# A change to a kernel

A Trainium2 kernel in Tile. Each change is traced through the code before it is run; then its result is given, and at the end why.

## The inputs

From the reference program:

~~~python
D_MODEL = 2048
BATCH = 1
SEQ = 256
DEPTH = 1
MEM_LEN = 256
D_MIX = 2 * D_MODEL
GM_WIDTH = D_MODEL // 2 * 2 // 2 * 2 // 2
GM_WIDTH = D_MIX // 2
GM_GROUPS = 4
GM_CHUNK = 128
SSM_WIDTH = D_MIX - GM_WIDTH
SSM_HEADDIM = 64
SSM_HEADS = SSM_WIDTH // SSM_HEADDIM
SSM_GROUPS = 8
SSM_STATE = 128
SSM_CONV = 4
SSM_CHUNK = 128
SSM_CONV_CH = SSM_WIDTH + 2 * SSM_GROUPS * SSM_STATE
IN_COLS = 2 * GM_WIDTH + SSM_WIDTH + SSM_CONV_CH + SSM_HEADS
XA_HEADS = 4
XA_HEADDIM = D_MODEL // XA_HEADS
D_FF = 5632
EPS = 1e-6
kernel_name = "hybrid_gmlp_ssd_macaron_memxattn"
_drawn_inputs = setup_inputs
def setup_inputs(seed: int = 0) -> dict:
    key = jax.random.key(seed)
    ks = jax.random.split(key, 32)
    f32 = jnp.float32
    def nrm(k, shape, scale):
        return jax.random.normal(k, shape, f32) * scale
    def gain(k, shape):
        return 1.0 + 0.1 * jax.random.normal(k, shape, f32)
    L = DEPTH
    dt0 = jnp.exp(jax.random.uniform(ks[12], (L, SSM_HEADS), f32) * (np.log(0.1) - np.log(0.001)) + np.log(0.001))
    dt_bias = dt0 + jnp.log(-jnp.expm1(-dt0))
    return {
        "x": nrm(ks[0], (BATCH, SEQ, D_MODEL), 1.0),
        "mem": nrm(ks[1], (BATCH, MEM_LEN, D_MODEL), 1.0),
        "ffn1_norm": gain(ks[2], (L, D_MODEL)),
        "ffn1_w_gu": nrm(ks[3], (L, D_MODEL, 2 * D_FF), D_MODEL ** -0.5),
        "ffn1_w_down": nrm(ks[4], (L, D_FF, D_MODEL), D_FF ** -0.5),
        "mix_norm": gain(ks[5], (L, D_MODEL)),
        "w_in": nrm(ks[6], (L, D_MODEL, IN_COLS), D_MODEL ** -0.5),
        "gm_v_norm": gain(ks[7], (L, GM_WIDTH)),
        "gm_w_s": nrm(ks[8], (L, GM_GROUPS, GM_CHUNK, GM_CHUNK), GM_CHUNK ** -0.5),
        "gm_b_s": gain(ks[9], (L, GM_GROUPS, GM_CHUNK)),
        "ssm_conv_w": nrm(ks[10], (L, SSM_CONV, SSM_CONV_CH), SSM_CONV ** -0.5),
        "ssm_conv_b": nrm(ks[11], (L, SSM_CONV_CH), 0.02),
        "ssm_dt_bias": dt_bias,
        "ssm_a_log": jnp.log(jax.random.uniform(ks[13], (L, SSM_HEADS), f32, 1.0, 16.0)),
        "ssm_d": gain(ks[14], (L, SSM_HEADS)),
        "ssm_norm": gain(ks[15], (L, SSM_WIDTH)),
        "w_out": nrm(ks[16], (L, D_MIX, D_MODEL), D_MIX ** -0.5),
        "xa_norm": gain(ks[17], (L, D_MODEL)),
        "mem_norm": gain(ks[18], (L, D_MODEL)),
        "xa_w_q": nrm(ks[19], (L, D_MODEL, D_MODEL), D_MODEL ** -0.5),
        "xa_w_kv": nrm(ks[20], (L, D_MODEL, 2 * D_MODEL), D_MODEL ** -0.5),
        "xa_w_o": nrm(ks[21], (L, D_MODEL, D_MODEL), D_MODEL ** -0.5),
        "ffn2_norm": gain(ks[22], (L, D_MODEL)),
        "ffn2_w_gu": nrm(ks[23], (L, D_MODEL, 2 * D_FF), D_MODEL ** -0.5),
        "ffn2_w_down": nrm(ks[24], (L, D_FF, D_MODEL), D_FF ** -0.5),
        "final_norm": gain(ks[25], (D_MODEL,)),
    }
def setup_inputs(seed=0):
    import zlib
    import numpy as np
    out = dict(_drawn_inputs(seed))
    spreads = {}
    factors = {'ssm_conv_b': 3.972, 'xa_norm': 7.312, 'mem_norm': 5.096, 'ffn2_norm': 6.719}
    for name, (base, spread) in spreads.items():
        noise = np.random.default_rng([zlib.crc32(name.encode()), seed]).standard_normal(out[name].shape)
        drawn = base * np.exp(spread * noise) if base else spread * noise
        out[name] = __import__('jax').numpy.asarray(drawn.astype(out[name].dtype))
    for name, factor in factors.items():
        out[name] = (out[name] * factor).astype(out[name].dtype)
    return out
~~~

## The kernel

This version passes the check below. Parts that the changes do not touch are left out, as marked.

~~~python
from contextlib import ExitStack
import concourse.bass as bass
import concourse.tile as tile
from concourse import mybir
from concourse.masks import make_identity
from concourse._compat import with_exitstack
F32 = mybir.dt.float32
F32R = mybir.dt.float32r
AF = mybir.ActivationFunctionType
ALU = mybir.AluOpType
AX = mybir.AxisListType
PSUM = bass.MemoryType.PSUM
DRAM = bass.MemoryType.DRAM
P = 128
D = 2048
S = 256
NT = S // P
DFF = 5632
GM = 2048
SSM = 2048
# ... lines 21 to 25 left out
XH = 4
XD = D // XH
EPS = 1e-6
BIG = 3.0e38
NC = 512
KG = 4
KP = 2
LOG1P_TERMS = 9
C_FFN1, C_MIX, C_SSM, C_XA, C_MEM, C_FFN2 = (16 * i for i in range(6))
# ... lines 35 to 39 left out
def hybrid_layer(ctx: ExitStack, tc: tile.TileContext, x, mem, w_gu1, w_dn1, w_in, w_s, w_out,
# ... lines 41 to 43 left out
    wraw = ctx.enter_context(tc.tile_pool(name="wraw", bufs=3))
    whigh = ctx.enter_context(tc.tile_pool(name="whigh", bufs=3))
    wlow = ctx.enter_context(tc.tile_pool(name="wlow", bufs=2))
    wsum = ctx.enter_context(tc.tile_pool(name="wsum", bufs=1))
    wshigh = ctx.enter_context(tc.tile_pool(name="wshigh", bufs=1))
    wslow = ctx.enter_context(tc.tile_pool(name="wslow", bufs=1))
    big = ctx.enter_context(tc.tile_pool(name="big", bufs=12))
    tmp = ctx.enter_context(tc.tile_pool(name="tmp", bufs=6))
    small = ctx.enter_context(tc.tile_pool(name="small", bufs=2))
    mm = ctx.enter_context(tc.tile_pool(name="mm", bufs=8, space=PSUM))
    dram = ctx.enter_context(tc.tile_pool(name="dram", bufs=1, space=DRAM))
    steps, put_off = [0], []
    def pe(ins):
        return tc.keep_in_program_order(ins)
    def matmul(out, lhsT, rhs, start=False, stop=False):
        return pe(nc.tensor.matmul(out, lhsT=lhsT, rhs=rhs, start=start, stop=stop))
    def transpose(out, in_, identity):
        return pe(nc.tensor.transpose(out=out, in_=in_, identity=identity))
    def later(fn, by=1):
        put_off.append((steps[0] + by, len(put_off), fn))
# ... lines 64 to 69 left out
    def slot(shape, dtype, name):
        return big.tile(shape, dtype, name=name, tag="slot")
    def half_k(dtype, name):
        return tmp.tile([P, NC], dtype, name=name, tag="t2k")
    def side(name):
# ... lines 75 to 82 stand in the diff
    rowb = const.tile([P, 3, HEADS], F32, name="rowb")
    nc.gpsimd.dma_start(out=rowb, in_=rows.rearrange("(o r) h -> o r h", o=1).broadcast_to([P, 3, HEADS]))
    ident = const.tile([P, P], F32, name="ident")
    make_identity(nc, ident)
    ones = const.tile([P, P], F32, name="ones")
# ... lines 88 to 91 left out
    nc.gpsimd.tensor_tensor(out=pair, in0=ident[:2 * HEADS, :HEADS], in1=ident[:2 * HEADS, HEADS:2 * HEADS], op=ALU.add)
    PLAIN = {(0, 0): 0, (0, 1): 1, (1, 0): 2, (1, 1): 3}
    FOR_SUMS = {(0, 0): 0, (1, 0): 1, (1, 1): 2, (0, 1): 3}
    def load(w, r0, cs, at, fine=False):
        raw = wraw.tile([P, 2 * KP, NC], F32, name="raw")
        rows = w[r0:r0 + KP * P, :]
        if at is PLAIN and cs[1] == cs[0] + NC:
            nc.sync.dma_start(out=raw.rearrange("p (k j) n -> p k j n", j=2), in_=rows[:, cs[0]:cs[0] + 2 * NC].rearrange(
                "(k p) (j n) -> p k j n", p=P, j=2))
            return raw
        if fine:
            for (k, j), b in at.items():
                nc.sync.dma_start(out=raw[:, b, :], in_=rows[k * P:(k + 1) * P, cs[j]:cs[j] + NC])
            return raw
        for j, c in enumerate(cs):
            b, e = at[0, j], at[1, j]
            src = rows[:, c:c + NC]
            if e > b:
                nc.sync.dma_start(out=raw[:, b:e + 1:e - b, :], in_=src.rearrange("(k p) n -> p k n", p=P))
                continue
# ... lines 112 to 117 stand in the diff
        return t
    def low(pool, x, hi, n):
        t = pool.tile([P, 2 * KP, NC], F32R, name="lo")
        nc.vector.tensor_tensor(out=t[:, :n], in0=x[:, :n], in1=hi[:, :n].bitcast(F32), op=ALU.subtract)
        return t
    def split(raw, fine=False):
        if not fine:
            hi = high(whigh, raw, 2 * KP)
            return hi, low(wlow, raw, hi, 2 * KP)
        hi = whigh.tile([P, 2 * KP, NC], F32R, name="hi")
        lo = wlow.tile([P, 2 * KP, NC], F32R, name="lo")
        for b in range(2 * KP):
            nc.scalar.copy(out=hi[:, b], in_=raw[:, b])
            nc.vector.tensor_tensor(out=lo[:, b], in0=raw[:, b], in1=hi[:, b].bitcast(F32), op=ALU.subtract)
        return hi, lo
    def split_sums(raw):
        t = wsum.tile([P, 4, NC], F32, name="sum")
        nc.vector.tensor_tensor(out=t[:, 0:2], in0=raw[:, 0:3:2], in1=raw[:, 3:4].broadcast_to([P, 2, NC]), op=ALU.add)
        nc.vector.tensor_tensor(out=t[:, 2], in0=t[:, 0], in1=raw[:, 2], op=ALU.add)
        nc.vector.tensor_tensor(out=t[:, 3], in0=t[:, 2], in1=raw[:, 1], op=ALU.add)
        hi = high(whigh, raw, 3)
        lo = low(wlow, raw, hi, 3)
# ... lines 140 to 142 left out
    ready = {}
    def proj_tok(w, r0, xts, cs, evac, kts=D // P):
        n = kts // KP
        ps = {}
        for i in range(n):
            hi, lo = split(load(w, r0 + i * KP * P, cs, PLAIN))
            order = [(t, k) for k in range(KP) for t in range(NT)]
            if i in (0, n - 1):
                order.sort()
            for t, k in order:
                if t not in ps:
                    ps[t] = [side("acc") for _ in range(2)]
                kt = i * KP + k
                xt = xts[kt // KG][:, kt % KG, :]
                xh, xl = xt[:, t * P:(t + 1) * P], xt[:, S + t * P:S + (t + 1) * P]
                first, last = kt == 0, kt == n * KP - 1
                for j in range(2):
                    matmul(ps[t][j], xh, hi[:, 2 * k + j], start=first)
                    matmul(ps[t][j], xh, lo[:, 2 * k + j])
                for j in range(2):
                    matmul(ps[t][j], xl, hi[:, 2 * k + j], stop=last)
# ... lines 164 to 173 stand in the diff
        s_at = [m for m, i in enumerate(order) if kinds[i] == "S"]
        c_at = [m for m, i in enumerate(order) if kinds[i] == "C"]
        banks = {}
        def product(name, pairs, stop):
            start = name not in banks
            if start:
                banks[name] = side("acc")
            seq = [x for ah, al, bh, bl in pairs for x in ((ah, bh), (ah, bl), (al, bh))]
            for m, (a, b) in enumerate(seq):
                matmul(banks[name], a, b, start=start and m == 0, stop=stop and m == len(seq) - 1)
        for m, i in enumerate(order):
            end = m == n - 1
            key = (id(w), r0, i, cs)
            sums = kinds[i] == "S"
            raw = ready.pop(key) if key in ready else load(w, r0 + i * KP * P, cs, FOR_SUMS if sums else PLAIN)
            if sums:
                parts = split_sums(raw)
                x = xps[i]
                names = ["m1", "m2", "m3", "m6", "m5", "m7", "m4"]
                if m == s_at[-1]:
                    names = ["m1", "m6", "m5", "m7", "m2", "m3", "m4"]
                for name in names:
                    f, b = {**SOWN, **SHARED}[name]
                    product(name, [(x[:, 0, f], x[:, 1, f], *parts[b])],
                            m == s_at[-1] if name in SHARED else end)
# ... lines 199 to 216 stand in the diff
                    if a == len(turns) // 2 - 1:
                        step(shut=s_at[0] <= m < s_at[-1], of=0.5)
                step(shut=s_at[0] - 1 < m < s_at[-1], of=0.5)
                continue
            step(shut=s_at[0] - 1 < m < s_at[-1])
    def proj_feat(w, xts, n0):
        ps = [side("acc").rearrange("p (c s) -> p c s", c=2) for _ in range(2)]
        for i in range(D // P // (2 * KP)):
            raw = wraw.tile([P, 2 * KP, NC], F32, name="raw")
            nc.sync.dma_start(out=raw, in_=w[2 * i * KP * P:2 * (i + 1) * KP * P, n0:n0 + NC].rearrange(
                "(k p) n -> p k n", p=P))
# ... lines 228 to 241 stand in the diff
        junk = half_k(F32, "junk")
        nc.scalar.activation(junk, src, AF.Square, accum_out=ss)
    def rstd_of(ss, name):
        n = ss.shape[1]
        r = small.tile([P, n], F32, name=f"rstd_{name}", bufs=1)
        ms = small.tile([P, n], F32, name="ms")
        nc.vector.tensor_reduce(out=ms, in_=ss, axis=AX.X, op=ALU.add)
        nc.vector.tensor_scalar(out=ms, in0=ms, scalar1=1.0 / D, scalar2=EPS, op0=ALU.mult, op1=ALU.add)
        nc.gpsimd.tensor_tensor(out=r, in0=ms, in1=neghalf[:, :n], op=ALU.pow)
        return r
    def to_operand(srcs, dst, q, c0=None, of=None):
        of = q if of is None else of
        ps = side("tpose").rearrange("p (k s) -> p k s", k=2)
        for k in range(2):
            for t in range(NT):
                transpose(out=ps[:, k, t * P:(t + 1) * P],
                          in_=srcs[t][:, (of + k) * P:(of + k + 1) * P], identity=ident)
        if c0 is None:
            hi = nc.scalar.copy(out=dst[:, q:q + 2, :S], in_=ps)
            lo = nc.vector.tensor_tensor(out=dst[:, q:q + 2, S:], in0=ps,
                                         in1=dst[:, q:q + 2, :S].bitcast(F32), op=ALU.subtract)
        else:
            for k in range(2):
                sc = col[:, c0 + of + k:c0 + of + k + 1]
                hi = nc.scalar.activation(dst[:, q + k, :S], ps[:, k, :], AF.Copy, scale=sc)
                lo = nc.vector.scalar_tensor_tensor(out=dst[:, q + k, S:], in0=ps[:, k, :], scalar=sc,
                                                    in1=dst[:, q + k, :S].bitcast(F32),
                                                    op0=ALU.mult, op1=ALU.subtract)
        return hi.ins, lo.ins
    def operand_later(srcs, to, name, c0=None, by=1):
        def half(q):
            if q == 0:
                to.append(slot([P, KG, 2 * S], F32R, name))
            return to_operand(srcs, to[at], q, c0)
        at = len(to) + sum(1 for o in owed if o is to)
        owed.append(to)
        def first():
            owed.remove(to)
            assert len(to) == at
            half(0)
            later(lambda: half(2), by=0)
# ... lines 283 to 318 stand in the diff
                                             op=ALU.subtract)
            return hi.ins, lo.ins
        def later(self, srcs, c0=None, by=1):
            for q in (0, 2):
                later(lambda q=q: self.add(srcs, q, c0), by)
    class Normed:
        def __init__(self, name, c0, kinds=None):
            self.name, self.c0 = name, c0
            self.xts = [] if kinds is None else Pieces(kinds, f"xp_{name}")
            self.ss = small.tile([P, NT, 4], F32, name=f"ss_{name}", bufs=1)
        def chunk(self, n, by=1):
            srcs = [h[n][:, t, :] for t in range(NT)]
            if isinstance(self.xts, Pieces):
                for i in (2 * n, 2 * n + 1):
                    later(lambda i=i: self.xts.put(i, srcs, i % 2 * KP, self.c0 + n * KG),
                          {4: 1, 6: 1.5, 5: 2.5, 7: 3}.get(i, by))
                later(lambda: self.stats(n), 3)
            else:
                operand_later(srcs, self.xts, f"xt_{self.name}{n}", self.c0 + n * KG, by)
                self.stats(n)
        def stats(self, n):
            for t in range(NT):
# ... lines 341 to 379 stand in the diff
                        total(g, ps, g, ALU.subtract if t else ALU.add)
                        nc.scalar.activation(g, g, AF.Silu, scale=nrm.rstd[:, t:t + 1])
                        return
                    total(u, ps, u)
                    nc.vector.scalar_tensor_tensor(out=g, in0=u, scalar=nrm.rstd[:, t:t + 1], in1=g,
                                                   op0=ALU.mult, op1=ALU.mult)
                    gs.append(g)
                if c == 0:
                    proj_sum(w_gu, 0, nrm.xts, FIRST_KINDS, (c * NC, DFF + c * NC), mid, evac, FIRST, fine)
# ... lines 389 to 429 stand in the diff
        n1.xts.put(i, [h[n][:, t, :] for t in range(NT)], q, n1.c0 + n * KG)
    idle = const.tile([P, S], F32, name="idle")
    nc.vector.memset(idle, 0.0)
    def keep_busy(n):
# ... lines 434 to 448 stand in the diff
    rstd_b, upper, lim = misc[:, 1536:1792], misc[:, 1792:1920], misc[:, 1920:2048]
    misc2 = wshigh.tile([P, 4, NC], F32, name="hi").rearrange("p a n -> p (a n)")
    nc.gpsimd.memset(upper, 1.0)
    nc.gpsimd.affine_select(out=upper, in_=upper, pattern=[[1, P]], compare_op=ALU.is_ge, fill=0.0,
                            base=0, channel_multiplier=-1)
# ... lines 454 to 456 left out
    U0, V0, Z0, X0, B0, DT0 = 0, GM, 2 * GM, 2 * GM + SSM, 2 * GM + 2 * SSM, 2 * GM + 2 * SSM + 2048
    rstd = nx.rstd
    def spread_rstd():
        rb_ps = side("rb")
        for t in range(NT):
            diag = half_k(F32, "diag")
            nc.vector.tensor_scalar(out=diag[:, :P], in0=ident, scalar1=rstd[:, t:t + 1], scalar2=None, op0=ALU.mult)
            matmul(rb_ps[:, t * P:(t + 1) * P], ones, diag[:, :P], start=True, stop=True)
        nc.scalar.copy(out=rstd_b, in_=rb_ps[:, :S])
    later(spread_rstd, by=3)
# ... lines 467 to 470 left out
    turn = [0]
# ... lines 472 to 484 left out
    raw_dt = wraw.tile([P, KG, NC], F32, name="raw")
# ... lines 486 to 488 left out
        wd = whigh.tile([P, 2 * KP, NC], F32R, name="hi").rearrange("p a n -> p (a n)")[:, :2 * NC]
        wd = wd.rearrange("p (k h) -> p k h", h=2 * HEADS)
        nc.scalar.copy(out=wd[:, :, :HEADS], in_=raw_dt)
# ... lines 492 to 497 left out
        nc.scalar.copy(out=dtf[:2 * HEADS, :], in_=pdt[:2 * HEADS, :])
# ... lines 499 to 512 left out
        nc.scalar.activation(ex, ex, AF.Exp, scale=-1.0)
# ... lines 514 to 553 left out
        ps = side("tpose")
# ... lines 555 to 557 left out
    for c in range(4):
        ps = proj_feat(w_in, nx.xts, B0 + c * NC)
        if c == 0:
            later(raw_dts)
        dst = bt if c < 2 else ctr
# ... lines 563 to 577 left out
        ps = proj_feat(w_in, nx.xts, X0 + c * NC)
# ... lines 579 to 610 left out
    def scan_apply(t, j):
        dec, xdt = scan["dec"], scan["xdt"]
        for q in range(2):
            yp = side("yp").rearrange("p (h d) -> p h d", d=HD)
            for i in range(8):
                hh = q * 8 + i
# ... lines 617 to 648 left out
        ps = side("tpose")
        for g in range(4):
            transpose(out=ps[:, g * P:(g + 1) * P], in_=wsr[:, g, :], identity=ident)
        nc.scalar.copy(out=wst, in_=ps.rearrange("p (g t) -> p g t", g=4))
        nc.gpsimd.affine_select(out=wst, in_=wst, pattern=[[0, 4], [1, P]], compare_op=ALU.is_ge, fill=0.0,
                                base=0, channel_multiplier=-1)
    later(gate_weights, by=2)
    v = [slot([P, 4, NC], F32, f"v{t}") for t in range(NT)]
    ss_v = small.tile([P, NT, 4], F32, name="ss_v", bufs=1)
    for i, (by, to) in enumerate(((3, 7), (7, 10), (13, 17), (17, 21))):
        later(lambda i=i: scan_start(i // 2, i % 2), by=by)
        later(lambda i=i: scan_apply(i // 2, i % 2), by=to)
    for c in (0, 2):
        def evac(t, ps):
            for j in range(2):
                nc.scalar.activation(v[t][:, c + j, :], ps[j], AF.Gelu_apprx_tanh, scale=rstd[:, t:t + 1])
                sum_sq(ss_v[:, t, c + j:c + j + 1], v[t][:, c + j, :])
        proj_tok(w_in, 0, nx.xts, (V0 + c * NC, V0 + (c + 1) * NC), evac)
    wss = []
    def mixed_weights():
        rstd_v = rstd_of(ss_v, "v")
        for t in range(NT):
            w1 = half_k(F32, "wss").rearrange("p (g t) -> p g t", g=4)
            nc.vector.tensor_scalar(out=w1, in0=wst, scalar1=rstd_v[:, t:t + 1], scalar2=None, op0=ALU.mult)
            wss.append(w1)
    def make_mixed(g):
        wn = half_k(F32, "wn")
        nc.gpsimd.dma_start(out=wn, in_=gm_vn[:, g * NC:(g + 1) * NC].broadcast_to([P, NC]))
        for t in range(NT):
            mx = side("mixed")
            matmul(mx, wss[t][:, g, :], v[t][:, g, :], start=True, stop=True)
            nc.vector.tensor_tensor(out=v[t][:, g, :], in0=mx, in1=wn, op=ALU.mult)
# ... lines 681 to 687 stand in the diff
            for j in range(2):
                g = half_k(F32, "gate")
                nc.scalar.activation(g, ps[j], AF.Gelu_apprx_tanh, scale=rstd[:, t:t + 1])
                nc.vector.scalar_tensor_tensor(out=g, in0=v[t][:, c + j, :],
                                               scalar=col[:, C_GB + c + j:C_GB + c + j + 1],
                                               in1=g, op0=ALU.add, op1=ALU.mult)
# ... lines 694 to 700 stand in the diff
            for j in range(2):
                g = half_k(F32, "gate")
                nc.scalar.activation(g, ps[j], AF.Silu, scale=rstd[:, t:t + 1])
                ys = y[t][:, (c + j) * 8:(c + j + 1) * 8, :].rearrange("p h d -> p (h d)")
                nc.vector.tensor_tensor(out=ys, in0=ys, in1=g, op=ALU.mult)
# ... lines 706 to 724 stand in the diff
    def prep_mem():
        ms = [slot([P, 4, NC], F32, f"mem{t}") for t in range(NT)]
        ss_mem = small.tile([P, NT, 4], F32, name="ss_mem", bufs=1)
        for t in range(NT):
            nc.gpsimd.dma_start(out=ms[t].rearrange("p c n -> p (c n)"), in_=mem[t * P:(t + 1) * P, :])
            for c in range(4):
                sum_sq(ss_mem[:, t, c:c + 1], ms[t][:, c, :])
        rstd_mem = rstd_of(ss_mem, "mem")
        for t in range(NT):
            nc.vector.tensor_scalar(out=ms[t], in0=ms[t], scalar1=rstd_mem[:, t:t + 1], scalar2=None, op0=ALU.mult)
        return ms
    def head_feat(w, xts, hd, name):
        dst = slot([P, KG, 2 * S], F32R, name)
        ps = proj_feat(w, xts, hd * XD)
# ... lines 739 to 751 stand in the diff
    def attend(hd, kt):
        lg = side("logits").rearrange("p (t m) -> p t m", t=NT)
        for t in range(NT):
            for i in range(4):
                qh, ql = qts[hd][:, i, t * P:(t + 1) * P], qts[hd][:, i, S + t * P:S + (t + 1) * P]
                matmul(lg[:, t, :], qh, kt[:, i, :S], start=(i == 0), stop=False)
                matmul(lg[:, t, :], qh, kt[:, i, S:])
                matmul(lg[:, t, :], ql, kt[:, i, :S], start=False, stop=(i == 3))
        mx = small.tile([P, NT], F32, name="mx")
        nc.vector.tensor_reduce(out=mx, in_=lg, axis=AX.X, op=ALU.max)
        nc.vector.scalar_tensor_tensor(out=mx, in0=mx, scalar=-1.0, in1=lscale, op0=ALU.mult, op1=ALU.mult)
        pr = half_k(F32, "probs").rearrange("p (t m) -> p t m", t=NT)
        sm = small.tile([P, NT], F32, name="sm")
        for t in range(NT):
            nc.scalar.activation(pr[:, t, :], lg[:, t, :], AF.Exp, bias=mx[:, t:t + 1], scale=lscale[:, t:t + 1],
                                 accum_out=sm[:, t:t + 1])
        nc.vector.reciprocal(out=sm, in_=sm)
        for t in range(NT):
            nc.vector.tensor_scalar(out=pr[:, t, :], in0=pr[:, t, :], scalar1=sm[:, t:t + 1], scalar2=None, op0=ALU.mult)
        later(lambda: turn_probs(hd, pr), by=2)
    def turn_probs(hd, pr):
        tps = side("tpose").rearrange("p (m s) -> p m s", m=2)
        for m in range(2):
            for t in range(NT):
                transpose(out=tps[:, m, t * P:(t + 1) * P], in_=pr[:, t, m * P:(m + 1) * P], identity=ident)
        split_to(pts[hd // 2][:, hd % 2], tps)
# ... lines 778 to 787 stand in the diff
            for m in range(NT):
                pt = pts[hd // 2][:, hd % 2, m, :]
# ... lines 790 to 809 stand in the diff
    def finish(n, t):
        if n not in fws:
# ... lines 812 to 830 stand in the diff
    import numpy as np
    import concourse.bacc as bacc
    from concourse.bass_utils import run_bass_kernel_spmd
    a = {k: np.asarray(v) for k, v in inputs.items()}
# ... lines 835 to 840 left out
    arrays = {
        "x": a["x"][0], "mem": a["mem"][0], "w_gu1": a["ffn1_w_gu"][0], "w_dn1": a["ffn1_w_down"][0],
        "w_in": a["w_in"][0], "w_s": a["gm_w_s"][0], "w_out": a["w_out"][0], "w_q": a["xa_w_q"][0],
        "w_kv": a["xa_w_kv"][0], "w_o": a["xa_w_o"][0], "w_gu2": a["ffn2_w_gu"][0], "w_dn2": a["ffn2_w_down"][0],
        "cols": cols, "rows": rows, "gm_vn": a["gm_v_norm"], "fin": a["final_norm"].reshape(1, D),
# ... lines 846 to 848 left out
    args = {k: nc.dram_tensor(f"in_{k}", v.shape, mybir.dt.from_np(v.dtype), kind="ExternalInput").ap()
            for k, v in arrays.items()}
    out = nc.dram_tensor("out_0", (S, D), F32, kind="ExternalOutput").ap()
# ... lines 852 to 855 left out
~~~

## The check

Each version is built for the chip and then run in the instruction-level simulator with its race detector on. The run must end, and the outputs must be finite and agree with the reference within bounds. A version can fail by a data race, a semaphore race, a deadlock, NaN or inf, wrong values, a read of memory that it has not written, or a refusal by the build. The simulator fills memory that was never written with NaN and refuses most reads of bytes that still belong to an earlier tile. Tile gives a tile its slot at its first write; tiles of one tag take their slots in the order in which the code first writes them, while other ready work may be reordered; a deadlock over slots is found when the kernel is built.

## Change 1, to the kernel above

~~~diff
--- before.py
+++ after.py
@@ -75,8 +75,13 @@
         return mm.tile([P, NC], F32, name=name, tag="bank")
     h = [const.tile([P, NT, NC], F32, name=f"h{n}") for n in range(4)]
     x_v = x.rearrange("(t p) d -> p t d", p=P)
+    def x_load(i, queue=nc.sync):
+        c = i * KP * P
+        queue.dma_start(out=h[c // NC][:, :, c % NC:c % NC + KP * P], in_=x_v[:, :, c:c + KP * P])
+    x_load(0, nc.scalar)
     col = const.tile([P, N_COLS], F32, name="col")
     nc.scalar.dma_start(out=col, in_=cols)
+    x_load(2, nc.scalar)
     warm = const.tile([P, 1], F32, name="warm")
     nc.vector.memset(warm, 0.0)
     nc.scalar.activation(warm, warm, AF.Silu)
@@ -112,6 +117,11 @@
             for k, x in enumerate((b, e)):
                 nc.sync.dma_start(out=raw[:, x, :], in_=src[k * P:(k + 1) * P, :])
         return raw
+    def behind(instructions):
+        order = ExitStack()
+        for ins in instructions:
+            order.enter_context(tc.issue_after(ins))
+        return order
     def high(pool, x, n):
         t = pool.tile([P, 2 * KP, NC], F32R, name="hi")
         nc.scalar.copy(out=t[:, :n], in_=x[:, :n])
@@ -164,10 +174,14 @@
                 if last:
                     evac(t, ps[t])
             step()
-    SOWN = {"m2": (3, 1), "m3": (7, 2), "m4": (2, 6)}
-    SHARED = {"m1": (1, 0), "m6": (6, 5), "m5": (5, 3), "m7": (4, 4)}
-    FORM = {(1, 0): 0, (0, 0): 1, (1, 1): 2, (0, 1): 3}
+    SOWN = {"m2": (2, 1), "m3": (7, 2), "m4": (3, 6)}
+    SHARED = {"m1": (0, 0), "m6": (6, 5), "m5": (5, 3), "m7": (4, 4)}
     HOME = {(0, 0): "m2", (0, 1): "m3", (1, 0): "m4", (1, 1): "c11"}
+    def tokens(x, k, t=None):
+        f, n = (0, NT) if t is None else (t, 1)
+        if len(x.shape) == 4:
+            return tuple(x[:, i, 2 * k + f:2 * k + f + n].rearrange("p f s -> p (f s)") for i in range(2))
+        return tuple(x[:, k, i * S + f * P:i * S + (f + n) * P] for i in range(2))
     def proj_sum(w, r0, xps, kinds, cs, mid, evac, order=None, fine=0):
         n = len(kinds)
         order = list(range(n)) if order is None else order
@@ -199,18 +213,15 @@
                     if m == s_at[-1] and name == "m7":
                         mid([banks[k] for k in ("m1", "m6", "m5", "m7")])
             else:
-                hi, lo = split(raw, m < fine)
                 x = xps[i]
-                def tok(t, k):
-                    if len(x.shape) == 4:
-                        return x[:, 0, FORM[t, k]], x[:, 1, FORM[t, k]]
-                    return x[:, k, t * P:(t + 1) * P], x[:, k, S + t * P:S + (t + 1) * P]
+                with behind(xps.made[i] if m < fine else ()):
+                    hi, lo = split(raw, m < fine)
                 turns = [((t, j), range(KP)) for t, j in HOME]
                 if m < fine:
                     turns = [((t, j), (k,)) for k in range(KP) for j in range(2) for t in range(NT)]
                 for a, ((t, j), ks) in enumerate(turns):
                     name = HOME[t, j]
-                    product(name, [(*tok(t, k), hi[:, 2 * k + j], lo[:, 2 * k + j]) for k in ks],
+                    product(name, [(*tokens(x, k, t), hi[:, 2 * k + j], lo[:, 2 * k + j]) for k in ks],
                             m == (c_at[-1] if name == "c11" else n - 1))
                     if end and ks[-1] == KP - 1:
                         evac(t, j, banks[name])
@@ -228,14 +239,18 @@
             hi, lo = split(raw)
             for k in range(2 * KP):
                 kt = 2 * i * KP + k
-                xt = xts[kt // KG][:, kt % KG, :]
+                if isinstance(xts, Pieces):
+                    xh, xl = tokens(xts[kt // KP], kt % KP)
+                else:
+                    xt = xts[kt // KG][:, kt % KG, :]
+                    xh, xl = xt[:, :S], xt[:, S:]
                 first, last = kt == 0, kt == D // P - 1
                 for c in range(4):
                     cs = slice(c * P, (c + 1) * P)
                     o = ps[c // 2][:, c % 2, :]
-                    matmul(o, hi[:, k, cs], xt[:, :S], start=first and c % 2 == 0)
-                    matmul(o, hi[:, k, cs], xt[:, S:])
-                    matmul(o, lo[:, k, cs], xt[:, :S], stop=last and c % 2 == 1)
+                    matmul(o, hi[:, k, cs], xh, start=first and c % 2 == 0)
+                    matmul(o, hi[:, k, cs], xl)
+                    matmul(o, lo[:, k, cs], xh, stop=last and c % 2 == 1)
             step()
         return ps
     def sum_sq(ss, src):
@@ -283,36 +298,45 @@
         later(first, by)
     owed = []
     class Pieces(dict):
-        def __init__(self, kinds, name):
-            self.kinds, self.name, self.half = kinds, name, None
+        def __init__(self, kinds, name, donor=None):
+            self.kinds, self.name, self.half, self.made, self.donor = kinds, name, None, {}, donor
         def add(self, srcs, q, c0):
             return self.put(len(self), srcs, q, c0)
+        def home(self, at):
+            kind, donor = self.kinds[at], self.donor
+            if self.half is None and donor is not None and len(donor) == len(donor.kinds):
+                self.half, donor.half = donor.half, None
+            if kind == "S":
+                dst = slot([P, 2, 8, P], F32R, self.name + "s")
+            elif self.half is None:
+                two = slot([P, 2, KP, 2 * S], F32R, self.name)
+                dst, self.half = two[:, 0], two[:, 1]
+            else:
+                dst, self.half = self.half, None
+            self[at] = dst
+            return dst
         def put(self, at, srcs, q, c0):
-            kind = self.kinds[at]
-            if kind == "C":
-                if self.half is None:
-                    two = slot([P, 2, KP, 2 * S], F32R, self.name)
-                    dst, self.half = two[:, 0], two[:, 1]
-                else:
-                    dst, self.half = self.half, None
-                self[at] = dst
-                return to_operand(srcs, dst, 0, c0, q)
-            dst = slot([P, 2, 8, P], F32R, self.name + "s")
-            self[at] = dst
+            dst = self.home(at)
+            if self.kinds[at] == "C":
+                self.made[at] = to_operand(srcs, dst, 0, c0, q)
+                return
             ps = side("tpose").rearrange("p (f s) -> p f s", f=4)
-            for f, (t, k) in enumerate(((1, 0), (0, 0), (1, 1), (0, 1))):
+            for f in range(4):
+                k, t = divmod(f, 2)
                 transpose(out=ps[:, f], in_=srcs[t][:, (q + k) * P:(q + k + 1) * P], identity=ident)
+            self.made[at] = self.sums(dst, ps, None if c0 is None else c0 + q)
+        def sums(self, dst, ps, c0=None):
             a = half_k(F32, "forms").rearrange("p (f s) -> p f s", f=4)
             if c0 is None:
                 nc.scalar.copy(out=a, in_=ps)
             else:
                 for k in range(2):
                     nc.scalar.activation(a[:, 2 * k:2 * k + 2], ps[:, 2 * k:2 * k + 2], AF.Copy,
-                                         scale=col[:, c0 + q + k:c0 + q + k + 1])
+                                         scale=col[:, c0 + k:c0 + k + 1])
             b = half_k(F32, "forms").rearrange("p (f s) -> p f s", f=4)
-            nc.vector.tensor_tensor(out=b[:, 0:2], in0=a[:, 0:1].broadcast_to([P, 2, P]), in1=a[:, 1:3], op=ALU.subtract)
-            nc.vector.tensor_tensor(out=b[:, 2], in0=a[:, 1], in1=b[:, 1], op=ALU.subtract)
-            nc.vector.tensor_tensor(out=b[:, 3], in0=a[:, 3], in1=b[:, 2], op=ALU.subtract)
+            nc.vector.tensor_tensor(out=b[:, 0:2], in0=a[:, 1:2].broadcast_to([P, 2, P]), in1=a[:, 0:4:3], op=ALU.subtract)
+            nc.vector.tensor_tensor(out=b[:, 2], in0=a[:, 0], in1=b[:, 1], op=ALU.subtract)
+            nc.vector.tensor_tensor(out=b[:, 3], in0=a[:, 2], in1=b[:, 2], op=ALU.subtract)
             for x, f0, f1 in ((a, 0, 4), (b, 4, 8)):
                 hi = nc.scalar.copy(out=dst[:, 0, f0:f1], in_=x)
                 lo = nc.vector.tensor_tensor(out=dst[:, 1, f0:f1], in0=x, in1=dst[:, 0, f0:f1].bitcast(F32),
@@ -341,39 +365,53 @@
                 sum_sq(self.ss[:, t, n:n + 1], h[n][:, t, :])
             if n == 3:
                 self.rstd = rstd_of(self.ss, self.name)
-    def add_proj(w, r0, xts, scale, done=None, **kw):
-        for n in range(0, 4, 2):
-            def evac(t, ps):
-                for j in range(2):
-                    hh = h[n + j][:, t, :]
-                    nc.vector.scalar_tensor_tensor(out=hh, in0=ps[j], scalar=scale, in1=hh, op0=ALU.mult, op1=ALU.add)
-            proj_tok(w, r0, xts, (n * NC, (n + 1) * NC), evac, **kw)
+    def axpy(y, a, x):
+        nc.vector.scalar_tensor_tensor(out=y, in0=x, scalar=a, in1=y, op0=ALU.mult, op1=ALU.add)
+    def parts_of(banks):
+        m1, m6, m5, m7 = banks
+        a, z, y, y2 = (half_k(F32, "part") for _ in range(4))
+        nc.scalar.copy(out=a, in_=m1)
+        total(z, m6, a, ALU.subtract)
+        total(y, m5, z)
+        total(z, m7, z)
+        total(y2, m7, y)
+        return a, y, z, y2
+    def add_sum(w, r0, xps, kinds, order, scale, done=None, each=None):
+        for n in (0, 2):
+            def mid(banks):
+                m1, m6, m5, m7 = banks
+                a, v, y = (half_k(F32, "part") for _ in range(3))
+                nc.scalar.copy(out=a, in_=m1)
+                total(v, m6, a, ALU.subtract)
+                axpy(h[n][:, 0, :], scale, a)
+                total(y, m5, v)
+                total(v, m7, v)
+                axpy(h[n + 1][:, 0, :], scale, y)
+                total(y, m7, y)
+                axpy(h[n][:, 1, :], -scale, v)
+                axpy(h[n + 1][:, 1, :], scale, y)
+            def evac(t, j, ps):
+                axpy(h[n + j][:, t, :], scale, ps)
+                if each is not None:
+                    each(n + j, t)
+            proj_sum(w, r0, xps, kinds[n // 2], (n * NC, (n + 1) * NC), mid, evac, order)
             if done is not None:
                 done(n)
                 done(n + 1)
-    def axpy(y, a, x):
-        nc.vector.scalar_tensor_tensor(out=y, in0=x, scalar=a, in1=y, op0=ALU.mult, op1=ALU.add)
     def total(out, a, b, op=ALU.add):
         nc.vector.tensor_tensor(out=out, in0=a, in1=b, op=op)
     GU_KINDS = "CSCSCSCC"
     FIRST_KINDS, FIRST = "CCCCCSCC", [0, 2, 4, 6, 1, 3, 5, 7]
-    DN_KINDS = {5: ("CCSCCSCCCC", None), 6: ("CCCCSCCSCCSC", [0, 1, 2, 3, 4, 5, 6, 7, 8, 10, 9, 11])}
+    DN_KINDS = {5: ("CCSCSCSCCC", None), 6: ("CCCCSCCSCCSS", [0, 1, 4, 2, 10, 3, 7, 5, 11, 6, 8, 9])}
     def ffn(nrm, w_gu, w_dn, done=None, each=None, fine=0):
         for c_from, c_to in ((0, 5), (5, 11)):
             kinds, turn = DN_KINDS[c_to - c_from]
-            hts = Pieces(kinds, "hid")
+            hts = Pieces(kinds, "hid", nrm.xts)
             for c in range(c_from, c_to):
                 m = {}
                 gs = []
                 def mid(banks):
-                    m1, m6, m5, m7 = banks
-                    for name in ("m1", "z", "y", "y2"):
-                        m[name] = half_k(F32, "part")
-                    nc.scalar.copy(out=m["m1"], in_=m1)
-                    total(m["z"], m6, m["m1"], ALU.subtract)
-                    total(m["y"], m5, m["z"])
-                    total(m["z"], m7, m["z"])
-                    total(m["y2"], m7, m["y"])
+                    m["m1"], m["y"], m["z"], m["y2"] = parts_of(banks)
                 def evac(t, j, ps):
                     g, u = (m["z"], m["y2"]) if t else (m["m1"], m["y"])
                     if j == 0:
@@ -389,41 +427,17 @@
                 else:
                     proj_sum(w_gu, 0, nrm.xts, GU_KINDS, (c * NC, DFF + c * NC), mid, evac)
                 hts.later(gs)
-            for n in (0, 2):
-                def mid(banks):
-                    m1, m6, m5, m7 = banks
-                    a, v, y = (half_k(F32, "part") for _ in range(3))
-                    nc.scalar.copy(out=a, in_=m1)
-                    total(v, m6, a, ALU.subtract)
-                    axpy(h[n][:, 0, :], 0.5, a)
-                    total(y, m5, v)
-                    total(v, m7, v)
-                    axpy(h[n + 1][:, 0, :], 0.5, y)
-                    total(y, m7, y)
-                    axpy(h[n][:, 1, :], -0.5, v)
-                    axpy(h[n + 1][:, 1, :], 0.5, y)
-                def evac(t, j, ps):
-                    axpy(h[n + j][:, t, :], 0.5, ps)
-                    if each is not None and c_to == 11:
-                        each(n + j, t)
-                proj_sum(w_dn, c_from * NC, hts, kinds, (n * NC, (n + 1) * NC), mid, evac, turn)
-                if done is not None and c_to == 11:
-                    done(n)
-                    done(n + 1)
+            last = c_to == 11
+            add_sum(w_dn, c_from * NC, hts, (kinds, kinds), turn, 0.5, done if last else None, each if last else None)
     n1 = Normed("ffn1", C_FFN1, GU_KINDS)
-    nc.sync.dma_start(out=h[0][:, :, :KP * P], in_=x_v[:, :, :KP * P])
-    def first_load(i):
-        ready[id(w_gu1), 0, i, (0, DFF)] = load(w_gu1, i * KP * P, (0, DFF), PLAIN, fine=i == 0)
-    def x_load(i):
-        c = i * KP * P
-        nc.sync.dma_start(out=h[c // NC][:, :, c % NC:c % NC + KP * P], in_=x_v[:, :, c:c + KP * P])
-    first_load(0)
-    x_load(2)
-    first_load(2)
-    for i in (1, 4):
-        x_load(i)
+    def first_load(i, fine=False):
+        ready[id(w_gu1), 0, i, (0, DFF)] = load(w_gu1, i * KP * P, (0, DFF), PLAIN, fine)
+    first_load(0, True)
+    first_load(2, True)
+    x_load(4)
+    x_load(6)
     first_load(4)
-    for i in (3, 6, 5, 7):
+    for i in (1, 3, 5, 7):
         x_load(i)
     def x_operand(i):
         n, q = i // 2, i % 2 * KP
@@ -434,15 +448,15 @@
         ps = side("idle")
         for i in range(n):
             matmul(ps[:, :S], idle[:, :P], idle, start=True, stop=True)
-    keep_busy(6)
+    keep_busy(3)
     x_operand(0)
-    keep_busy(4)
-    for i, by in ((2, 0.5), (1, 1.5), (4, 1.5), (6, 2), (3, 2.5), (5, 3), (7, 3.5)):
+    keep_busy(2)
+    for i, by in ((2, 0.5), (4, 1), (6, 1.5), (1, 2), (3, 2.5), (5, 3), (7, 3.5)):
         later(lambda i=i: x_operand(i), by=by)
     for n in range(4):
         later(lambda n=n: n1.stats(n), by=4 + n / 2)
     nx = Normed("mix", C_MIX)
-    ffn(n1, w_gu1, w_dn1, nx.chunk, fine=1)
+    ffn(n1, w_gu1, w_dn1, nx.chunk, fine=2)
     misc = wsum.tile([P, 4, NC], F32, name="sum").rearrange("p a n -> p (a n)")
     btok = misc[:, :1024].rearrange("p (g n) -> p g n", g=GROUPS)
     wst = misc[:, 1024:1536].rearrange("p (g t) -> p g t", g=4)
@@ -681,7 +695,8 @@
     mixed_weights()
     for g in range(4):
         later(lambda g=g: make_mixed(g), by=2 + g)
-    ats = []
+    OUT_KINDS = "CCCCSCSC", "SCSCSCSC"
+    ats = Pieces(OUT_KINDS[0], "at")
     for c in (0, 2):
         gss = [[], []]
         def evac(t, ps):
@@ -694,7 +709,7 @@
                 gss[j].append(g)
         proj_tok(w_in, 0, nx.xts, (U0 + c * NC, U0 + (c + 1) * NC), evac)
         for j in range(2):
-            operand_later(gss[j], ats, "at", by=1 + j)
+            ats.later(gss[j], by=1 + j)
     ss_m = small.tile([P, NT, 4], F32, name="ss_m", bufs=1)
     for c in (0, 2):
         def evac(t, ps):
@@ -706,19 +721,22 @@
                 sum_sq(ss_m[:, t, c + j:c + j + 1], ys)
         proj_tok(w_in, 0, nx.xts, (Z0 + c * NC, Z0 + (c + 1) * NC), evac)
     rstd_m = rstd_of(ss_m, "m")
-    mts = []
+    mts = Pieces(OUT_KINDS[1], "mt")
     def m_operand(c):
         gs = []
         for t in range(NT):
             ys = y[t][:, c * 8:c * 8 + 8, :].rearrange("p h d -> p (h d)")
             nc.vector.tensor_scalar(out=ys, in0=ys, scalar1=rstd_m[:, t:t + 1], scalar2=None, op0=ALU.mult)
             gs.append(ys)
-        operand_later(gs, mts, "mt", C_SSM + c * KG)
+        mts.later(gs, C_SSM + c * KG)
     for c in range(4):
-        later(lambda c=c: m_operand(c), by=2 + c)
-    add_proj(w_out, 0, ats, 1.0, kts=GM // P)
+        later(lambda c=c: m_operand(c), by=1 + c)
     na = Normed("xa", C_XA)
-    add_proj(w_out, GM, mts, 1.0, na.chunk, kts=SSM // P)
+    class Both:
+        made = {}
+        def __getitem__(self, i):
+            return ats[i] if i < 8 else mts[i - 8]
+    add_sum(w_out, 0, Both(), ("CCCCCCSC" + OUT_KINDS[1], OUT_KINDS[0] + OUT_KINDS[1]), None, 1.0, na.chunk)
     def split_to(dst, src):
         nc.scalar.copy(out=dst[:, :, :S], in_=src)
         nc.vector.tensor_tensor(out=dst[:, :, S:], in0=src, in1=dst[:, :, :S].bitcast(F32), op=ALU.subtract)
@@ -739,13 +757,14 @@
         for i in range(2):
             split_to(dst[:, 2 * i:2 * i + 2, :], ps[i])
         return dst
-    qts, mem_ts = [], []
+    MEM_KINDS = "CCCCCCSS"
+    qts, mem_ts = [], Pieces(MEM_KINDS, "memt")
     for hd in range(XH):
         qts.append(head_feat(w_q, na.xts, hd, "qt"))
         if hd == 0:
             ms = prep_mem()
         for c in ((), (0,), (1, 2), (3,))[hd]:
-            operand_later([ms[t][:, c, :] for t in range(NT)], mem_ts, "memt", C_MEM + c * KG)
+            mem_ts.later([ms[t][:, c, :] for t in range(NT)], C_MEM + c * KG)
     lscale = small.tile([P, NT], F32, name="lscale", bufs=1)
     nc.vector.tensor_scalar(out=lscale, in0=na.rstd, scalar1=float(XD) ** -0.5, scalar2=None, op0=ALU.mult)
     pts = [slot([P, 2, 2, 2 * S], F32R, f"pts{i}") for i in range(2)]
@@ -778,10 +797,9 @@
     for hd in range(XH):
         kt = head_feat(w_kv, mem_ts, hd, "kt")
         later(lambda hd=hd, kt=kt: attend(hd, kt))
-    ots = []
+    O_KINDS = "CCCSCSCC"
+    ots = Pieces(O_KINDS, "ot")
     def weigh(hd, vv, q):
-        if q == 0:
-            ots.append(slot([P, KG, 2 * S], F32R, "ot"))
         op = side("o").rearrange("p (k s) -> p k s", k=2)
         for k in range(2):
             fs = slice((q * 2 + k) * P, (q * 2 + k + 1) * P)
@@ -790,20 +808,29 @@
                 matmul(op[:, k, :], vv[:, m, 0, fs], pt[:, :S], start=(m == 0), stop=False)
                 matmul(op[:, k, :], vv[:, m, 0, fs], pt[:, S:])
                 matmul(op[:, k, :], vv[:, m, 1, fs], pt[:, :S], start=False, stop=(m == NT - 1))
-        split_to(ots[hd][:, q * 2:q * 2 + 2, :], op)
+        at = len(ots)
+        dst = ots.home(at)
+        if O_KINDS[at] == "C":
+            split_to(dst, op)
+        else:
+            ots.sums(dst, op.rearrange("p k (t s) -> p (k t) s", t=NT))
     for hd in (0, 2):
         vvs = [slot([P, 2, 2, XD], F32R, "vv") for _ in range(2)]
-        def evac(m, ps):
-            for j in range(2):
-                nc.scalar.copy(out=vvs[j][:, m, 0, :], in_=ps[j])
-                nc.vector.tensor_tensor(out=vvs[j][:, m, 1, :], in0=ps[j], in1=vvs[j][:, m, 0, :].bitcast(F32),
-                                        op=ALU.subtract)
-        proj_tok(w_kv, 0, mem_ts, (D + hd * XD, D + (hd + 1) * XD), evac)
+        parts = {}
+        def mid(banks):
+            parts.update(enumerate(parts_of(banks)))
+        def evac(m, j, ps):
+            x = parts[2 * m + j]
+            total(x, ps, x, ALU.subtract if (m, j) == (1, 0) else ALU.add)
+            nc.scalar.copy(out=vvs[j][:, m, 0, :], in_=x)
+            nc.vector.tensor_tensor(out=vvs[j][:, m, 1, :], in0=x, in1=vvs[j][:, m, 0, :].bitcast(F32),
+                                    op=ALU.subtract)
+        proj_sum(w_kv, 0, mem_ts, MEM_KINDS, (D + hd * XD, D + (hd + 1) * XD), mid, evac, [0, 1, 2, 6, 3, 7, 4, 5])
         for j in range(2):
             for q in range(2):
                 later(lambda hd=hd, j=j, q=q, vv=vvs[j]: weigh(hd + j, vv, q), by=1 + j)
     n2 = Normed("ffn2", C_FFN2, GU_KINDS)
-    add_proj(w_o, 0, ots, 1.0, n2.chunk, kts=D // P)
+    add_sum(w_o, 0, ots, (O_KINDS, O_KINDS), None, 1.0, n2.chunk)
     ss_f = small.tile([P, NT, 4], F32, name="ss_f", bufs=1)
     o_v = out.rearrange("(t p) d -> p t d", p=P)
     fws = {}
@@ -812,19 +839,19 @@
             fws[n] = half_k(F32, "fw")
             nc.gpsimd.dma_start(out=fws[n], in_=fin[:, n * NC:(n + 1) * NC].broadcast_to([P, NC]))
         sum_sq(ss_f[:, t, n:n + 1], h[n][:, t, :])
+        if n < 2:
+            nc.vector.tensor_tensor(out=h[n][:, t, :], in0=h[n][:, t, :], in1=fws[n], op=ALU.mult)
         if n < 3:
-            nc.vector.tensor_tensor(out=h[n][:, t, :], in0=h[n][:, t, :], in1=fws[n], op=ALU.mult)
             return
         r = rstd_of(ss_f[:, t:t + 1, :], f"f{t}")
         for m in (3, 0, 2, 1):
             o = h[m][:, t, :]
-            if m == 3:
-                nc.vector.scalar_tensor_tensor(out=o, in0=o, scalar=r, in1=fws[n], op0=ALU.mult, op1=ALU.mult)
-            elif m == 2:
-                nc.vector.tensor_scalar(out=o, in0=o, scalar1=r, scalar2=None, op0=ALU.mult)
+            if m > 1:
+                nc.vector.scalar_tensor_tensor(out=o, in0=o, scalar=r, in1=fws[m], op0=ALU.mult, op1=ALU.mult)
             else:
                 nc.scalar.mul(o, o, r)
-            (nc.scalar if t and m < 2 else nc.sync).dma_start(out=o_v[:, t, m * NC:(m + 1) * NC], in_=o)
+            queue = nc.sync if m > 1 else nc.scalar if t else nc.gpsimd
+            queue.dma_start(out=o_v[:, t, m * NC:(m + 1) * NC], in_=o)
     ffn(n2, w_gu2, w_dn2, each=finish)
     assert not put_off
 def kernel(**inputs):
~~~

### Trace

1. Diff inventory, in order.
- Preamble: `x_load` moves up. Blocks 0 and 2 of `h` load on the ACT queue, around `col`.
- `behind` wraps `tc.issue_after`.
- Form indices, `tokens`, and the `proj_sum` C branch change.
- `proj_feat` accepts `Pieces`.
- `Pieces` gains `home`, `sums`, `made`, `donor`. Slots are tag "slot" (12), forms are "t2k" (6).
- `add_proj` becomes `add_sum`; `parts_of` is new; `DN_KINDS` changes.
- Start order of loads changes, and `fine=2`.
- `ats`, `mts`, `mem_ts`, `ots` become `Pieces`; `Both` joins two of them.
- The V projection uses `proj_sum`.
- `finish` changes scaling and output queues.

2. Initial loads. Blocks 0, 2 (scalar), 4, 6, 1, 3, 5, 7 (sync) make all eight 256-column parts of `h`, each named once and disjoint. `ready` takes loads 0, 2, 4, three "raw" tiles in `bufs=3`. Keys `(id, 0, i, (0, DFF))` match those popped at m=0, 1, 2 of `FIRST`.

3. Is `made[2]` present at m=1? `fine=2` reads `xps.made[2]`. `x_operand(2)` is due at 0.5. At m=0 there are 8 turns, and `step(..., of=0.5)` fires at a=3, reaching 0.5. `s_at=[6]`, so `shut` is false. The body of `step` is left out, but this due time is unchanged and piece 2 was already needed at m=1. Pieces 4 (due 1) and 6 (1.5) precede m=2, 3; 1, 3, 5, 7 (2 to 3.5) precede m=4 to 7. The added edges run from later splits to earlier copies on one engine, so there is no cycle.

4. Form algebra. New f = 2k+t. The old order (t1k0, t0k0, t1k1, t0k1) maps 0→1, 1→0, 2→3, 3→2. Old b0,b1 = a0−a1, a0−a2 becomes a1−a0, a1−a3, which is `a[:, 1:2]` against `a[:, 0:4:3]`. Old b2 = a1−b1 becomes `a[:, 0]`; old b3 = a3−b2 becomes `a[:, 2]`. `SOWN` m2 3→2, m4 2→3, `SHARED` m1 1→0: all consistent. `a[:, 2k:2k+2]` is still one k, so the column scale is right.

5. `tokens`. For 4-D x with t given, index 2k+t and 128 columns. With t=None, two adjacent forms give 256 contiguous columns in order t0, t1, the width `proj_feat` writes. For 3-D x, `i*S+f*P` picks hi or lo. `GU_KINDS` S pieces 1 and 3 read as C in `FIRST` return plain forms.

6. Does every `proj_sum` end on a C piece? `evac` is only called in the C branch at `end`. DN5 ends at 9 (C). DN6 has order 0,1,4,2,10,3,7,5,11,6,8,9, a permutation of 12, ending at 9 (C). w_out ends at 15 (C), O at 7 (C), MEM at 5 (C). Closed.

7. Are pieces written before use? Hidden pieces 10, 11 fall due one step after the last gate-up. The S indices of DN6 sit at m=2,4,6,8; the steps of m=0 and m=1 are not shut, and 10 is read at m=4, 11 at m=8. `m_operand(3)` is due at 4 and its pieces at 5. w_out pass 0 has `s_at[0]=6`, so steps up to m=5 are open, and piece 8 is first read at m=8. `weigh` for heads 2, 3 is due at 1 and 2; O's first S is m=3, piece 4 is read at m=4. `turn_probs(3)` is due at 3; the end of m=2 gives shut `2 < 2`, false. Memory pieces 6, 7 are put at step 1 of the first K head, read at i=3.

8. Slots in the FFN. `n1.xts` has three S and five C, so 6 slots with a spare half. The donor test needs all 8 pieces; then `hts` piece 0 takes the half. Group 1 adds three S and three C slots: 12. Group 2 holds 6 before pieces 10, 11: 6+6=12. The two extra slots come when the finished gate-up releases `xts`.

9. Slots in w_out. `ats` takes 3+2=5, `mts` 2+4=6. If both `y` tiles are slots (their allocation is left out), `mts` piece 6 is the thirteenth. Its wait ends when `y` is released, after piece 7's transposes. Those need one bank and piece 7's destination is a half that piece 5 opened, so no circle forms.

10. Slots at pass 2 of w_out: 11 held, and `na` chunks 0 and 1 want 2, giving 13. The second chunk waits for the slot of `ats` pieces 0 and 1, last read at m=1. Its two "tpose" banks plus four accumulators make 6 of 8, so the m=1 matmuls can proceed. The weight copies use other tags and can be ordered ahead. The wait ends before the eight-bank stretch at m=4.

11. Slots in attention. At the last query head `na.xts` 4, `qts` 4, `ms` 2, memory 3 make 13, but that `qt` write follows the last read of `na.xts`. Values: memory 5, `pts` 2, `vv` 2, `ots` 3 make 12; the next `vv` pair follows the old pair's `weigh` reads.

12. "t2k" tiles. U pass 2 keeps 4 gates while an S piece takes 2 forms: 6. Pieces 10 and 11 each use 2 forms beside 2 sources. In the V projection 4 parts live from m=5, after "probs" is turned and early `weigh` calls are done. In pass n=2 of the last `add_sum`, fw2 and fw3 live beside "junk". All fit.

13. `wsum` has one buffer and `misc` holds it after the first FFN. w_out's sums now need it. The printed last uses (`wst` in `mixed_weights`, the scan calls due by 21) precede w_out, which starts after 48 steps from V. The remaining lines of the scan are left out; printed lines show no later read.

14. Values. `parts_of` returns a, y, z, y2, indexed 2m+j as (0,0), (0,1), (1,0), (1,1). Only (1,0) uses ps−z, matching the gate-up `evac`. `add_sum` keeps −scale·v for h[n] row 1. `ots.sums` sees `(k t)` = 2k+t. The PSUM operand is one per VectorE instruction, which respects the Trainium skill's PSUM page on two PSUM inputs.

15. `finish`. Columns n<2 are multiplied early, m>1 in the fused form with `fws[m]`. `fws[2]` is made by `finish(2,0)` before `finish(3,0)`. No column is scaled twice or missed. The gpsimd stores are same-dtype copies out of SBUF, legal there.

16. Weighing: no fault follows from the printed lines. The riskiest new accesses are the thirteenth-slot waits of steps 9 and 10. They are closed by PE progress that needs no slot, the last read of `ats` pieces 0 and 1 being at m=1. Residual risk is scheduler handling of those waits and hidden lines. A pass is forecast.

Verdict before the run: it passes the check (chance of passing: 81 in 100).

### Result

The version passed the check. It also gave the right result on a Trainium2 chip.

## Why change 1 passed

A near version deadlocked:

~~~text
DeadlockException: Deadlock detected!
Tile hid_15630 (needed by I-15636, InstTensorCopy from kernel.py::275) is waiting for a slot of tag 'slot' of pool 'big' (bufs=12); all of that tag's slots are held by hid_14374, hid_14696, hid_15325, hids_14680, hids_14995, hids_15309, xp_ffn2_13695, xp_ffn2_14036, xp_ffn2_14138, xp_ffn2s_13705, xp_ffn2s_13731, xp_ffn2s_14105.
Tile acc_15702 (needed by I-15703, InstMatmult from kernel.py::59) is waiting for a slot of tag 'bank' of pool 'mm' (bufs=8); all of that tag's slots are held by acc_15595, acc_15602, acc_15609, acc_15616, acc_15684, acc_15694, acc_15698, tpose_15631.
[cut]
~~~

From that version to this one:

~~~diff
--- before.py
+++ after.py
@@ -299,10 +299,12 @@
     owed = []
     class Pieces(dict):
-        def __init__(self, kinds, name, half=None):
-            self.kinds, self.name, self.half, self.made = kinds, name, half, {}
+        def __init__(self, kinds, name, donor=None):
+            self.kinds, self.name, self.half, self.made, self.donor = kinds, name, None, {}, donor
         def add(self, srcs, q, c0):
             return self.put(len(self), srcs, q, c0)
         def home(self, at):
-            kind = self.kinds[at]
+            kind, donor = self.kinds[at], self.donor
+            if self.half is None and donor is not None and len(donor) == len(donor.kinds):
+                self.half, donor.half = donor.half, None
             if kind == "S":
                 dst = slot([P, 2, 8, P], F32R, self.name + "s")
@@ -405,6 +407,5 @@
         for c_from, c_to in ((0, 5), (5, 11)):
             kinds, turn = DN_KINDS[c_to - c_from]
-            hts = Pieces(kinds, "hid", nrm.xts.half)
-            nrm.xts.half = None
+            hts = Pieces(kinds, "hid", nrm.xts)
             for c in range(c_from, c_to):
                 m = {}
~~~

The place that separates the two versions is the first FFN group's slot count. `GU_KINDS = "CSCSCSCC"` holds 3 S tiles and 3 C tiles, the last C tile half empty, for both groups. DN_KINDS[5], `"CCSCSCSCCC"`, has 3 S and 7 C pieces. Alone it needs 3 + 4 slots, and 6 + 7 = 13 exceeds `bufs=12`. With the spare half it needs 3 + 3, so 12.

`home` takes the half only under `len(donor) == len(donor.kinds)`. The first hidden piece is put after the c=0 projection, which has read all eight inputs, so piece 7 has opened its half by then.

The near version read `nrm.xts.half` at construction. For ffn2 the printed code gives only pieces 0 to 3 by then: C pieces 0 and 2 fill one tile, so the half was None. Its message shows this: three xp_ffn2, three xp_ffn2s, three hid and three hids fill 12, and hid_15630, by count piece 9, is the thirteenth. Its tpose_15631 fills the eighth bank while acc_15702 waits; the inputs stay held for the second group. In ffn1, `x_operand(0)` ran first, so a half existed.

The deciding rule, 12 slots held until last use, comes from the code and the message.

The trace in hindsight. Step 8 decided it: 6 slots with a spare half, the eight-piece test, 12 in group 1, then 6 + 6 before pieces 10 and 11. Recounting gives the same numbers. It did not ask when the half exists relative to construction, which is what the near version got wrong, and step 16 ranked other waits as riskier. The pass settles the doubts of steps 9 and 10 about thirteenth-slot waits. Steps 3, 9 and 13 leaned on left-out lines: the body of `step`, the allocation of `y` and the remaining scan lines using `misc`.

To carry over. When a new tile set borrows a spare half from one filled by deferred calls, check whether that half exists when it is taken, and count the slots for the case where it is None.
